# A change to a kernel

A Trainium2 kernel in raw Bass. Each change is traced through the code before it is run; then its result is given, and at the end why.

## The inputs

From the reference program:

~~~python
D_MODEL = 1024
BATCH = 1
SEQ = 512
DEPTH = 1
POOL_WIDTH = D_MODEL // 2
POOL_WINDOWS = (2, 4, 8, 16)
N_POOL_GROUPS = len(POOL_WINDOWS)
POOL_GROUP = POOL_WIDTH // N_POOL_GROUPS
HEAD_DIM = 64
N_HEADS = (D_MODEL // 2) // HEAD_DIM
N_KV = 2
HEADS_PER_KV = N_HEADS // N_KV
Q_WIDTH = N_HEADS * HEAD_DIM
KV_WIDTH = N_KV * HEAD_DIM
CMP_STRIDE = 16
CMP_BLOCK = 2 * CMP_STRIDE
CMP_HIDDEN = 4 * HEAD_DIM
SLC_BLOCK = 64
N_SELECT = 16
WINDOW = 512
Q_BLOCK = SLC_BLOCK
ALIBI_MAX = 8.0
MIX_SIZES = (POOL_WIDTH, Q_WIDTH, KV_WIDTH, KV_WIDTH, KV_WIDTH, KV_WIDTH, KV_WIDTH, KV_WIDTH, 3 * N_HEADS, 2 * D_MODEL)
MIX_IN = sum(MIX_SIZES)
V_SLOTS = (3, 5, 7)
D_FF = 2816
ALPHA = (2.0 * DEPTH) ** 0.25
BETA = (8.0 * DEPTH) ** -0.25
LN_EPS = 1e-5
NEG = -1e30
FORCE = 1e9
kernel_name = 'hybrid_pool_nsa_macaron_block'
~~~

The reference program's inputs, by name, type and shape:

~~~text
x: float32 [1, 512, 1024]
c: float32 [1, 1024]
ln_in_g: float32 [1024]
ln_in_b: float32 [1024]
w_ada: float32 [1, 1024, 9216]
b_ada: float32 [1, 9216]
ffn1_w_in: float32 [1, 1024, 5632]
ffn1_w_out: float32 [1, 2816, 1024]
ln1_g: float32 [1, 1024]
ln1_b: float32 [1, 1024]
w_mix_in: float32 [1, 1024, 3864]
pool_w: float32 [1, 4, 128, 128]
pool_scale: float32 [1, 512]
cmp_pos_k: float32 [1, 32, 64]
cmp_k_w1: float32 [1, 2048, 256]
cmp_k_w2: float32 [1, 256, 64]
cmp_pos_v: float32 [1, 32, 64]
cmp_v_w1: float32 [1, 2048, 256]
cmp_v_w2: float32 [1, 256, 64]
w_branch_a: float32 [1, 512, 1024]
w_branch_b: float32 [1, 512, 1024]
w_mix_out: float32 [1, 1024, 1024]
ln2_g: float32 [1, 1024]
ln2_b: float32 [1, 1024]
ffn2_w_in: float32 [1, 1024, 5632]
ffn2_w_out: float32 [1, 2816, 1024]
ln3_g: float32 [1, 1024]
ln3_b: float32 [1, 1024]
~~~

## The kernel

This version passes the check below. Parts that the changes do not touch are left out, as marked.

~~~python
import math
from contextlib import ExitStack
import numpy as np
import concourse.bass as bass
from concourse import mybir
F32 = mybir.dt.float32
F32R = mybir.dt.float32r
ALU = mybir.AluOpType
ACT = mybir.ActivationFunctionType
AX = mybir.AxisListType
P = 128
D = 1024
T = 512
KT = D // P
TT = T // P
F = 2816
FT = F // P
HEADS, HEAD = 8, 64
GROUPS = 2
HPG = HEADS // GROUPS
STRIDE = 16
N_CMP = T // STRIDE - 1
# ... lines 23 to 44 left out
C_BADA, C_LNG, C_LNB, C_PSCALE, C_C = 0, 72, 104, 136, 140
# ... lines 46 to 52 left out
TURN_BANK = [4, 5, 7]
# ... lines 54 to 57 left out
HALF = T // 2
GROUP = 4
LATE = {1: [7], 2: [5, 6, 7]}
GROUP_BANK = {1: [0, 1, 2, 3], 2: [2, 3, 4, 5]}
SUM_BANK = 6
ROW_BANK = {1: [7, 5], 2: [7, 1]}
LOW_BANK = {1: 4, 2: 0}
SUMS_AT, ROWS_AT = (4, 1), (13, 5)
Z0 = {1: 0, 2: 7, 3: 12}
ZH0 = {1: 0, 2: 2}
S0 = {1: 0, 2: 7, 3: 14}
QA0 = {1: 0, 2: 6, 3: 10}
Q0 = {1: 4, 2: 11, 3: 16}
LOW_DVE = [[0, 5], [0]]
LOW_POOL = [[k for k in range(KT) if k not in LOW_DVE[h]] for h in range(2)]
FIRST_LOADS = [("a", 0), ("p", 0), ("a", 1), ("p", 1), ("a", 2), ("a", 3), ("p", 2), ("a", 4), ("a", 5), ("p", 3),
# ... lines 74 to 80 stand in the diff
O_X = SBUF_BASE
O_HHI = O_X + 4 * KT * T
O_HLO = O_HHI + 4 * KT * T
O_RAW = O_HLO + 4 * KT * T
O_WHI = O_RAW + 2 * 4096
O_WLO = O_WHI + 4 * 4096
O_ADARAW = O_WLO + 4 * 4096
O_ACC = O_ADARAW + 3 * 2048
O_SCR = O_ACC + 3 * 4096
O_REGION = O_SCR + 4 * 2048
# ... lines 91 to 97 left out
def part(h):
    return slice(HALF * h, HALF * h + HALF)
# ... lines 100 to 106 left out
def build(nc, xT, cols, ada_w, ada1, ffn_in, ffn_out, mix_w, pool_w, branch_w, mixout_w,
          w1, w2, pos, ident_in, dist_in, cbias_in, cmask_in, icnt_in, out):
    with ExitStack() as ctx:
# ... lines 110 to 112 left out
        X = at("X", [P, KT, T], O_X)
        h_hi = at("h_hi", [P, KT, T], O_HHI, F32R)
        h_lo = at("h_lo", [P, KT, T], O_HLO, F32R)
# ... lines 116 to 120 left out
        scr = at("scr", [P, 4, T], O_SCR)
        hh = at("hh", [P, KT, T], O_ADARAW)
        hbuf = at("hbuf", [P, KT, T], O_REGION + 20480)
# ... lines 124 to 135 left out
        V = at("V", [P, 2, TT, P], R + 12288)
# ... lines 137 to 143 left out
        cbias = at("cbias", [P, TT, HEADS, N_CMP], R + 40960)
# ... lines 145 to 147 left out
        Pc = at("Pc", [P, TT, HEADS, CPAD], R + 51200)
        cmask = at("cmask", [P, TT, CPAD], R + 55296)
        G = at("G", [P, TT, 24], R + 55808)
# ... lines 151 to 159 left out
        tokens = at("tokens", [P, TT, D], O_HHI)
# ... lines 161 to 164 left out
        ident = at("ident", [P, P], o)
        ones = at("ones", [P, P], o + 512)
# ... lines 167 to 169 left out
        mod = at("mod", [P, 6, 8], o + 2432)
# ... lines 171 to 175 left out
        st = at("st", [P, 8, TT], o + 4352)
        colp = at("colp", [P, 24], o + 4480)
        inv = at("inv", [P, 4], o + 4576)
        assert o + 4592 <= 229376
        psum = ctx.enter_context(nc.psum_tensor("psum", [P, 8, T], F32))
        def bank(n, w=T):
            return psum[:, n, 0:w]
        def sem(name):
            return ctx.enter_context(nc.semaphore(name))
# ... lines 185 to 198 left out
        ada_used = sem("ada_used")
        ada_acc_start = sem("ada_acc_start")
        ada_cols = sem("ada_cols")
        ada_taken = sem("ada_taken")
        dve_chain = sem("dve_chain")
        act_chain = sem("act_chain")
        s_added = sem("s_added")
# ... lines 206 to 211 stand in the diff
        rows_copied = sem("rows_copied")
        pick_made = sem("pick_made")
        cpad_made = sem("cpad_made")
        x_summed = sem("x_summed")
        x_sums_taken = sem("x_sums_taken")
        x_stats = sem("x_stats")
        first_rows = sem("first_rows")
# ... lines 219 to 226 stand in the diff
        tokens_dve = sem("tokens_dve")
        turned_back = sem("turned_back")
        last_act = sem("last_act")
        last_dve = sem("last_dve")
        cmp_turned = sem("cmp_turned")
        cmp_hidden_T = sem("cmp_hidden_T")
        var_done = sem("var_done")
        std_done = sem("std_done")
        mod_ready = sem("mod_ready")
        scaled = sem("scaled")
        xhat_done = sem("xhat_done")
        h_made = sem("h_made")
        h_hi_done = sem("h_hi_done")
        h_split = sem("h_split")
# ... lines 241 to 248 left out
        z_done = sem("z_done")
# ... lines 250 to 300 left out
        ADA_CHUNK = {1: 2, "mix": 5, 2: 8}
# ... lines 302 to 310 left out
        def _(sp):
            def panel(p, src, width=1024, slot=None):
                need(sp, split_done, p - 1)
                sp.dma_start(raw[:, slot, 0:width], src).then_inc(raw_landed[slot], 16)
            def ada_unit(phase, step, q):
                u = ADA_BASE[phase] + N_ADA[phase] * step + q
                need(sp, ada_used, u - (2 if N_ADA[phase] == 6 else 1))
                col = (ADA_CHUNK[phase] + q // 2) * 1024 + (q % 2) * 512
                sp.dma_start(ada_raw[:, q % 3, :], ada_w[step, :, col:col + 512]).then_inc(
# ... lines 320 to 371 left out
            for i in range(4):
                sp.dma_start(X[:, 2 * i:2 * i + 2, :], xT[:, 2 * i:2 * i + 2, :]).then_inc(
# ... lines 374 to 399 left out
            def branch_panel(i):
                m, j = divmod(i, 3)
                if m < KT:
                    src = branch_w[m, :, :] if j == 2 else mix_w[k8 + 2 * m + j, :, :]
# ... lines 404 to 416 left out
            for m in range(KT):
# ... lines 418 to 421 left out
                sp.dma_start(out[m, :, :], X[:, m, :]).then_inc(out_stored, 16)
            sp.wait_ge(out_stored, 16 * KT)
        @block.gpsimd
        def _(gp):
            gp.memset(ones[:, :], 1.0).then_inc(memset_done, 1)
            gp.memset(cpad[:, :, :], 0.0).then_inc(memset_done, 1)
            gp.memset(inv[:, 0:2], 0.5 / D)
            gp.memset(inv[:, 2:4], 1.0 / D).then_inc(memset_done, 1)
            def split(p, slot):
                gp.wait_ge(split_hi, p + 1)
                gp.tensor_tensor(w_lo[:, slot, :], raw[:, slot % 2, :], w_hi[:, slot, :].bitcast(F32),
                                 ALU.subtract).then_inc(split_done, 1)
# ... lines 434 to 454 left out
            def normalize(u):
                for t in range(TT - 1):
# ... lines 457 to 461 left out
            def low(L, h, m):
                gp.wait_ge(h_hi_done, 8 + 16 * (L - 1) + 8 * h + m + 1)
                gp.tensor_tensor(h_lo[:, m, part(h)], hh[:, m, part(h)], h_hi[:, m, part(h)].bitcast(F32),
                                 ALU.subtract).then_inc(h_low_pool, 1)
# ... lines 466 to 493 left out
        def _(pe):
# ... lines 495 to 499 left out
            def panel_over_h(p, wslot, b, h_wait=None):
                pe.wait_ge(split_done, p + 1)
                for k in range(KT):
                    if h_wait is not None:
                        pe.wait_ge(h_split, h_wait + k + 1)
                    ins = product(bank(b), wslot, k, h_hi[:, k, :], h_lo[:, k, :], k == 0, k == KT - 1)
                ins.then_inc(panels_used, 1)
            def turn_modulation(s, b, taken):
                need(pe, ada_taken, taken)
                for m in range(8):
                    ins = pe.transpose(psum[:, b + m // 4, (m % 4) * P:(m % 4) * P + P],
                                       acc[:, s, m * P:(m + 1) * P], ident[:, :])
                ins.then_inc(ada_cols, 1)
            def first_modulation_rows(k):
# ... lines 514 to 517 left out
                if k >= 2:
                    pe.wait_ge(first_mod, k - 1)
# ... lines 520 to 524 left out
            def first_modulation_cols(k):
                b = 6 + k % 2
                pe.wait_ge(first_rows_taken, k + 1)
                for i in range(2):
                    ins = pe.matmul(psum[:, b, 2 * P + 2 * i:2 * P + 2 * i + 2], arow[:, k, P * i:P * i + P],
                                    ones[:, 0:2], start=True, stop=True)
                ins.then_inc(first_cols, 1)
            def first_norm():
                for m in range(KT):
# ... lines 534 to 536 left out
                    pe.matmul(psum[q:q + 32, 0, :], ones[:, 0:32], X[:, m, :], start=(m < 2), stop=(m >= 6))
                    pe.wait_ge(x_squared if m % 2 else sq_done, m // 2 + 1)
                    ins = pe.matmul(psum[64 + q:96 + q, 0, :], ones[:, 0:32], hbuf[:, m, :],
                                    start=(m < 2), stop=(m >= 6))
                ins.then_inc(x_summed, 1)
            def first_norm_columns():
                pe.wait_ge(pick_made, 5)
                pe.wait_ge(x_sums_taken, 1)
                for t in range(TT):
                    ins = pe.matmul(psum[:, 1, 2 * t:2 * t + 2], sqsum[:, t * P:(t + 1) * P], pick[:, :],
                                    start=True, stop=True)
                ins.then_inc(x_stats, 1)
            def first_norm_row(i):
                pe.wait_ge(stats_small, i + 1)
                for t in range(TT):
                    ins = pe.matmul(psum[:, 2 + i, t * P:(t + 1) * P], st[:, (0, 5)[i], t:t + 1].broadcast_to([P, P]),
# ... lines 553 to 561 stand in the diff
                    for m in tiles:
                        ins = pe.transpose(psum[:, 2 * t + m // 4, (m % 4) * P:(m % 4) * P + P],
# ... lines 564 to 577 stand in the diff
                            pe.wait_ge(var_done, 6)
                        turn(t, range(4 * half, 4 * half + 4)).then_inc(tokens_turned, 1)
                for m in range(KT):
                    half = m // 4
                    if m % 4 == 0:
                        pe.wait_ge(tokens_act, 2 * half + 2)
                        pe.wait_ge(tokens_dve, 2 * half + 2)
                    for t in range(TT):
                        ins = pe.transpose(psum[:, 2 * (m % 4) + half, t * P:(t + 1) * P],
                                           tokens[:, t, m * P:(m + 1) * P], ident[:, :])
                    ins.then_inc(turned_back, 1)
            def turned_sums(L, h):
                late = len(LATE[L])
                for i, added in enumerate((sum_half, q_half)):
                    pe.wait_ge(added, ZH0[L] + late * (h + 1))
                    for t in range(2):
                        to = HALF * i + P * t
                        ins = pe.transpose(psum[:, SUM_BANK, to:to + P], scr[:, i, HALF * h + P * t:HALF * h + P * t + P],
                                           ident[:, :])
                ins.then_inc(stats_ready, 1)
            def rows(L, h):
                pe.wait_ge(stats_small, 2 * L + h + 1)
                for i in range(2):
                    for t in range(2):
                        to = HALF * i + P * t
                        ins = pe.transpose(psum[:, ROW_BANK[L][h], to:to + P],
                                           st[:, (7, 6)[i], 2 * h + t:2 * h + t + 1].broadcast_to([P, P]), ident[:, :])
# ... lines 605 to 610 left out
            def group(L):
                p0 = (B_MIX, B_FFN2)[L - 1]
                for h in range(2):
                    for k in range(KT):
# ... lines 615 to 621 left out
                        for m in range(GROUP):
                            ins = product(psum[:, GROUP_BANK[L][m], part(h)], k // 2, GROUP * (k % 2) + m,
                                          h_hi[:, k, part(h)], h_lo[:, k, part(h)], k == 0, k == KT - 1)
# ... lines 625 to 628 left out
            def feed_forward(n):
# ... lines 630 to 635 left out
                if n == 1:
                    for i in range(FIRST * KT):
                        k, m = divmod(i, FIRST)
                        if m == 0:
                            pe.wait_ge(h_split, k + 1)
# ... lines 641 to 648 left out
                        ins = product(bank(m), (i // 8) % 4, i % 8, h_hi[:, k, :], h_lo[:, k, :], k == 0, k == KT - 1)
# ... lines 650 to 654 left out
                else:
                    group(2)
                    pe.wait_ge(xhat_done, 40)
                    for k in range(KT):
                        if k % 4 == 0:
                            pe.wait_ge(split_done, base + GROUP + k // 4 + 1)
                        for gu in range(2):
                            ins = product(bank(gu), k // 4, 2 * (k % 4) + gu, h_hi[:, k, :], h_lo[:, k, :],
# ... lines 663 to 673 left out
                zb = Z0[1 if n == 1 else 3]
                ada0 = 0 if n == 1 else 6
                def out_tiles(it):
                    for m4 in range(3 if it == 1 and n == 1 else 4):
# ... lines 678 to 680 left out
                        if not isinstance(it, int) or m >= 2:
                            pe.wait_ge(z_done, zb + m - 1)
# ... lines 683 to 696 left out
                if n == 1:
                    for h in range(2):
                        pe.wait_ge(z_done, 6 + h)
                        k = 0
                        for j, kn in enumerate(OUT_SPLIT):
                            if h == 0:
                                pe.wait_ge(split_done, ob + 21 + j + 1)
                            for kk in range(kn):
                                ins = product(psum[:, 5 - h, part(h)], 1 + j, kk, act_hi[:, k, part(h)],
                                              act_lo[:, k, part(h)], k == 0, k == FT - 1)
# ... lines 707 to 716 left out
            for i in range(WARM):
                pe.matmul(psum[:, 7, 0:P], ones[:, :], ones[:, :], start=True, stop=True)
            first_norm()
            first_norm_columns()
            first_modulation_rows(0)
            pe.wait_ge(ident_landed, 16)
            first_norm_row(0)
# ... lines 724 to 729 stand in the diff
                n = MIX8.index(name)
                if name in ("q1", "q2"):
                    pe.wait_ge(kv_blocks, 4 if name == "q1" else 8)
                elif n > KT:
                    pe.wait_ge(act_evac, n - 3)
                elif name == "u3":
                    pe.wait_ge(xhat_done, 24)
# ... lines 737 to 754 left out
            for t in range(TT):
                ins = pe.transpose(psum[:, 4, P * t:P * t + P], vT[:, 0, t * P:(t + 1) * P], ident[:, :])
# ... lines 757 to 760 left out
            for kt in range(HID_T):
                ins = pe.transpose(psum[:, 3, P * kt:P * kt + P], scr[:, 0, P * kt:P * kt + P], ident[:, :])
# ... lines 763 to 779 left out
            for t in range(TT):
                for j in range(HPG):
                    col = ((t % 2) * HPG + j) * 2 * N_CMP
                    ins = pe.matmul(psum[:, 6 + t // 2, col:col + 2 * N_CMP], qT[:, j, t * P:(t + 1) * P],
# ... lines 784 to 812 left out
            for t in range(TT):
# ... lines 814 to 826 left out
            for g in range(GROUPS):
                pe.wait_ge(poolout_split, g + 1)
                for t in range(TT):
# ... lines 830 to 839 left out
            def turn(u, i):
# ... lines 841 to 853 left out
                col = 0
# ... lines 855 to 925 left out
            for m in range(LATE[2][0]):
# ... lines 927 to 929 left out
                if m >= 2:
                    pe.wait_ge(z_done, Z0[2] + m - 1)
# ... lines 932 to 939 left out
            for h in range(2):
                for i, m in enumerate(LATE[2]):
                    p = B_MIXOUT + m
                    if h == 0 and i < 2:
                        pe.wait_ge(z_done, Z0[2] + m - 1)
# ... lines 945 to 948 left out
                    for k in range(KT):
                        ins = product(psum[:, (m + h) % 2, part(h)], p % 4, k, mixed_hi[:, k, part(h)],
                                      mixed_lo[:, k, part(h)], k == 0, k == KT - 1)
# ... lines 952 to 957 left out
        def _(act):
            chain = [0]
            def link(ins):
                chain[0] += 1
                ins.then_inc(act_chain, 1)
                act.wait_ge(act_chain, chain[0])
# ... lines 964 to 976 left out
            def square(L, m):
                act.wait_ge(z_done, Z0[L] + m + 1)
                if m >= 2:
                    act.wait_ge(q_added, QA0[L] + max(m - 2, 1))
                act.activation(scr[:, 2 + m % 2, :], X[:, m, :], ACT.Square).then_inc(sq_done, 1)
# ... lines 982 to 985 left out
            def norm():
# ... lines 987 to 990 left out
                def make_h(m):
                    act.wait_ge(xhat_done, m + 1)
                    act.wait_ge(first_mod, m + 1)
                    act.activation(hbuf[:, m, :], X[:, m, :], ACT.Identity,
                                   bias=mod[:, 1, m:m + 1], scale=mod[:, 0, m:m + 1]).then_inc(h_made, 1)
                def make_hi(m):
                    act.wait_ge(h_made, m)
# ... lines 998 to 1007 stand in the diff
                for m in range(KT):
                    for p in FIRST_SPLITS[m]:
                        split(p, p % 4, loads_of(p))
                        todo[0] += 1
                    if m + 1 < KT:
                        make_h(m + 1)
                        make_hi(m + 1)
# ... lines 1015 to 1019 left out
            def scale_x(L, m):
                act.wait_ge(xhat_done, (8, 24, 40)[L] if L else m + 1)
                act.activation(X[:, m, :], X[:, m, :], ACT.Identity,
                               bias=mod[:, 3, m:m + 1], scale=mod[:, 2, m:m + 1]).then_inc(x_scaled, 1)
            def square_half(L, i, h):
# ... lines 1025 to 1027 left out
                if m < KT - 1:
                    act.wait_ge(q_added, QA0[L] + m - 2)
                to = psum[:, ROW_BANK[L][h], 0:HALF] if m == KT - 1 else scr[:, 2 + m % 2, part(h)]
                act.activation(to, X[:, m, part(h)], ACT.Square).then_inc(sq_half, 1)
            def norm_halves(L):
# ... lines 1033 to 1038 left out
                def make_first(h):
                    act.wait_ge(xhat_done, 8 + 16 * (L - 1) + 8 * h + 1)
                    act.activation(h_hi[:, 0, part(h)], X[:, 0, part(h)], ACT.Identity,
                                   bias=mod[:, 1, 0:1], scale=mod[:, 0, 0:1]).then_inc(h_hi_done, 1)
                def make(h, m):
                    act.wait_ge(xhat_done, 8 + 16 * (L - 1) + 8 * h + m + 1)
                    to = psum[:, LOW_BANK[L], 0:HALF] if m in LOW_DVE[h] else hh[:, m, part(h)]
                    act.activation(to, X[:, m, part(h)], ACT.Identity,
                                   bias=mod[:, 1, m:m + 1], scale=mod[:, 0, m:m + 1]).then_inc(h_made, 1)
                    act.wait_ge(h_made, 7 + 14 * (L - 1) + 7 * h + m)
                    act.activation(h_hi[:, m, part(h)], to, ACT.Copy).then_inc(h_hi_done, 1)
# ... lines 1050 to 1077 left out
                    make(1, m)
                split_before(p0 + 2)
                if L == 1:
                    act.dma_start(cmask[:, :, :], cmask_in[:, :, :]).then_inc(mixc_landed, 16)
                    act.dma_start(dist[:, :], dist_in[:, :]).then_inc(mixc_landed, 16)
                for m in range(4):
                    scale_x(L, m)
                split_before(p0 + 3)
# ... lines 1086 to 1096 stand in the diff
                for half in range(2):
                    for t in TOKEN_ACT:
                        act.wait_ge(tokens_turned, 4 * half + t + 1)
                        act.activation(tokens[:, t, 512 * half:512 * half + 512], bank(2 * t + half), ACT.Identity,
                                       bias=st[:, 7, t:t + 1], scale=st[:, 5, t:t + 1]).then_inc(tokens_act, 1)
                act.wait_ge(mod_ready, 4)
                for m in LAST_ACT:
                    act.wait_ge(turned_back, m + 1)
                    act.activation(X[:, m, :], bank(2 * (m % 4) + m // 4), ACT.Identity,
                                   bias=mod[:, 3, m:m + 1], scale=mod[:, 2, m:m + 1]).then_inc(last_act, 1)
            def feed_forward(n):
                base, cb = in_base(n), chunk_base(n)
                def chunk(it, c2, b=None):
                    c = 2 * it + c2
                    if not (isinstance(c, int) and c == 0):
                        act.wait_ge(hidden_made, cb + c)
                        act.activation(act_hi[:, c - 1, :] if isinstance(c, int) else
                                       act_hi[:, bass.ds(c - 1, 1), :].rearrange("p o t -> p (o t)"),
                                       scr[:, 1 - c2, :], ACT.Copy).then_inc(act_hi_done, 1)
# ... lines 1116 to 1119 left out
                    act.activation(scr[:, c2, :], bank(2 * c2 if b is None else b), ACT.Tanh,
                                   scale=0.5).then_inc(tanh_done, 1)
# ... lines 1122 to 1149 left out
                act.activation(act_hi[:, FT - 1, :], scr[:, (FT - 1) % 2, :], ACT.Copy).then_inc(act_hi_done, 1)
            act.dma_start(colv[:, :], cols[:, :]).then_inc(cols_landed, 16)
            act.dma_start(ident[:, :], ident_in[:, :]).then_inc(ident_landed, 16)
            act.wait_ge(cols_landed, 16)
            act.activation(cact[:, :], colv[:, C_C:C_C + 8], ACT.Tanh, scale=0.5).then_inc(c_tanh, 1)
            act.preload_act_table(ACT.Sqrt)
            for m in range(0, KT, 2):
                act.wait_ge(x_landed[m // 2], 16)
                act.activation(hbuf[:, m, :], X[:, m, :], ACT.Square).then_inc(sq_done, 1)
# ... lines 1159 to 1173 left out
            def take_q(j):
                wait_used(taken(f"q{j}"))
                act.activation(qT[:, j, :], bank(MIX_BANK[f"q{j}"]), ACT.Copy, scale=HEAD ** -0.5).then_inc(act_evac, 1)
# ... lines 1177 to 1185 left out
            act.activation(vT[:, 0, :], bank(MIX_BANK["gate"]), ACT.Tanh, scale=0.5).then_inc(act_evac, 1)
# ... lines 1187 to 1194 left out
            sq = scr[:, 1, 0:256]
            act.activation(sq, hb, ACT.Square).then_inc(cmp_sq, 1)
            act.wait_ge(cmp_arg, 1)
            act.activation(sq, sq, ACT.Tanh, scale=GELU_A).then_inc(cmp_tanh, 1)
# ... lines 1199 to 1217 left out
            def take_turned(u, i):
# ... lines 1219 to 1224 left out
                src = bank(TURN_BANK[i % 3], w * len(heads)).rearrange("p (h c) -> p h c", c=w)
                act.activation(dst, src, ACT.Copy).then_inc(turned_act, 1)
# ... lines 1227 to 1236 left out
            for g in range(4):
                act.wait_ge(pool_mixed, g + 1) if g < 3 else act.wait_ge(panels_used, taken("poolw"))
                act.activation(pool_hi[:, g, :], bank(4 + g), ACT.Copy,
                               scale=colv[:, C_PSCALE + g:C_PSCALE + g + 1]).then_inc(poolout_hi, 1)
# ... lines 1241 to 1263 left out
            for m in range(KT):
                b = 4 * (m % 2)
                for q in range(2):
# ... lines 1267 to 1269 left out
                    act.activation(tab[:, m % 2, q, :], bank(b + q), ACT.Tanh, scale=0.5).then_inc(br_tanh, 1)
# ... lines 1271 to 1288 left out
        def _(dve):
            chain = [0]
            def link(ins):
                chain[0] += 1
                ins.then_inc(dve_chain, 1)
                dve.wait_ge(dve_chain, chain[0])
            summed = [0]
            def sums(L, m):
# ... lines 1297 to 1301 left out
                dve.wait_ge(z_done, Z0[L] + m + 1)
                a = X[:, 0, :] if m == 1 else scr[:, 0, :]
                dve.tensor_tensor(scr[:, 0, :], a, X[:, m, :], ALU.add).then_inc(s_added, 1)
            def squares(L, m):
                dve.wait_ge(sq_done, Q0[L] + m + 1)
                if m > 1:
                    dve.wait_ge(q_added, QA0[L] + m - 1)
                a = scr[:, 2, :] if m == 1 else scr[:, 1, :]
                dve.tensor_tensor(scr[:, 1, :], a, scr[:, 2 + m % 2, :], ALU.add).then_inc(q_added, 1)
            def modulation(b, chunk):
                for i in range(2):
                    ins = dve.tensor_reduce(colp[:, 4 * i:4 * i + 4],
                                            bank(b + i).rearrange("p (m c) -> p m c", c=P), AX.X, ALU.add)
                link(ins)
                dve.tensor_tensor(ada[:, 8 * chunk:8 * chunk + 8], colp[:, 0:8],
                                  colv[:, C_BADA + 8 * chunk:C_BADA + 8 * chunk + 8],
                                  ALU.add).then_inc(ada_taken, 1)
            def norm_columns(L):
                g = colv[:, C_LNG + 8 * L:C_LNG + 8 * L + 8]
                b = colv[:, C_LNB + 8 * L:C_LNB + 8 * L + 8]
                if L < 3:
                    sh = ada[:, 24 * L:24 * L + 8]
                    sc = ada[:, 24 * L + 8:24 * L + 16]
                    link(dve.tensor_scalar(mod[:, 5, :], sc, 1.0, None, ALU.add))
                    dve.scalar_tensor_tensor(mod[:, 0, :], mod[:, 5, :], -0.5, g, ALU.mult, ALU.mult)
                    link(dve.tensor_tensor(mod[:, 1, :], mod[:, 5, :], b, ALU.mult))
                    dve.tensor_scalar(mod[:, 2, :], g, -0.5 * ALPHA, None, ALU.mult)
                    dve.tensor_scalar(mod[:, 3, :], b, ALPHA, None, ALU.mult)
                    dve.tensor_tensor(mod[:, 1, :], mod[:, 1, :], sh, ALU.add).then_inc(mod_ready, 1)
                else:
                    dve.tensor_scalar(mod[:, 2, :], g, -0.5, None, ALU.mult)
                    dve.tensor_scalar(mod[:, 3, :], b, 1.0, None, ALU.mult).then_inc(mod_ready, 1)
            def first_norm():
                stats = psum[:, 1, :]
                dve.wait_ge(x_stats, 1)
                dve.tensor_copy(st[:, 0, :], stats[:, 0:2 * TT:2]).then_inc(stats_small, 1)
                dve.wait_ge(stats_small, 1)
                link(dve.tensor_tensor(st[:, 2, :], stats[:, 0:2 * TT:2], st[:, 0, :], ALU.mult))
                link(dve.tensor_tensor(stats[:, 16:20], stats[:, 1:2 * TT:2], st[:, 2, :], ALU.subtract))
                dve.tensor_scalar(stats[:, 20:24], stats[:, 16:20], 0.0, EPS, ALU.max, ALU.add).then_inc(var_done, 1)
                dve.wait_ge(std_done, 1)
                link(dve.reciprocal(st[:, 6, :], stats[:, 24:28]))
                link(dve.tensor_tensor(stats[:, 28:32], stats[:, 20:24], st[:, 6, :], ALU.mult))
                link(dve.tensor_tensor(stats[:, 32:36], stats[:, 28:32], st[:, 6, :], ALU.mult))
# ... lines 1346 to 1362 stand in the diff
                link(dve.tensor_tensor(st[:, 6, :], st[:, 5, :], st[:, 5, :], ALU.mult))
                link(dve.tensor_tensor(st[:, 6, :], st[:, 6, :], st[:, 3, :], ALU.mult))
                dve.scalar_tensor_tensor(st[:, 5, :], st[:, 6, :], 3.0, st[:, 5, :], ALU.subtract,
                                         ALU.mult).then_inc(stats_small, 1)
            def late_bank(L, i, h):
                return 5 - h if L == 1 else (LATE[L][i] + h) % 2
            def late_part(L, i):
                m = LATE[L][i]
# ... lines 1371 to 1373 left out
                dve.tensor_tensor(scr[:, 0, :], scr[:, 0, :], X[:, m, :], ALU.add).then_inc(s_added, 1)
            def late_tile(L, i, h):
# ... lines 1376 to 1383 left out
                dve.scalar_tensor_tensor(X[:, m, part(h)], psum[:, late_bank(L, i, h), part(h)], mod[:, 4, m:m + 1],
                                         X[:, m, part(h)], ALU.mult, ALU.add).then_inc(z_half, 1)
            def late_sum(L, i, h):
# ... lines 1387 to 1389 left out
                dve.scalar_tensor_tensor(scr[:, 0, part(h)], psum[:, late_bank(L, i, h), part(h)], mod[:, 4, m:m + 1],
                                         scr[:, 0, part(h)], ALU.mult, ALU.add).then_inc(sum_half, 1)
            def late_square(L, i, h):
# ... lines 1393 to 1397 left out
                else:
                    dve.wait_ge(q_added, QA0[L] + LATE[L][0] - 1)
                src = psum[:, ROW_BANK[L][h], 0:HALF] if m == KT - 1 else scr[:, 2 + m % 2, part(h)]
                dve.tensor_tensor(scr[:, 1, part(h)], src, scr[:, 1, part(h)], ALU.add).then_inc(q_half, 1)
            def variance(L, h):
                ts = slice(2 * h, 2 * h + 2)
                stats = psum[:, ROW_BANK[L][h], 0:16]
                dve.wait_ge(stats_ready, 2 * (L - 1) + h + 1)
                dve.wait_ge(q_half, ZH0[L] + len(LATE[L]) * (h + 1))
                link(dve.tensor_reduce(stats[:, 0:4].rearrange("p (i t) -> p i t", i=2),
                                       bank(SUM_BANK).rearrange("p (i t c) -> p i t c", i=2, c=P), AX.X, ALU.add))
                link(dve.tensor_scalar(st[:, 7, ts], stats[:, 0:2], 1.0 / D, None, ALU.mult))
                link(dve.scalar_tensor_tensor(st[:, 2, ts], stats[:, 0:2], 1.0 / D, st[:, 7, ts], ALU.mult, ALU.mult))
                link(dve.scalar_tensor_tensor(stats[:, 6:8], stats[:, 2:4], 1.0 / D, st[:, 2, ts],
                                              ALU.mult, ALU.subtract))
                dve.tensor_scalar(stats[:, 8:10], stats[:, 6:8], 0.0, EPS, ALU.max, ALU.add).then_inc(var_done, 1)
            def factor(L, h):
# ... lines 1415 to 1417 left out
                link(dve.reciprocal(st[:, 5, ts], stats[:, 10:12]))
                link(dve.tensor_tensor(stats[:, 12:14], stats[:, 8:10], st[:, 5, ts], ALU.mult))
                link(dve.tensor_tensor(stats[:, 14:16], stats[:, 12:14], st[:, 5, ts], ALU.mult))
                dve.scalar_tensor_tensor(st[:, 6, ts], stats[:, 14:16], 3.0, st[:, 5, ts], ALU.subtract,
                                         ALU.mult).then_inc(stats_small, 1)
            def normalize(L, h, m):
# ... lines 1424 to 1426 left out
                dve.tensor_tensor(X[:, m, part(h)], X[:, m, part(h)], psum[:, b, 0:HALF], ALU.subtract).then_inc(scaled, 1)
                dve.wait_ge(scaled, n)
                dve.tensor_tensor(X[:, m, part(h)], X[:, m, part(h)], psum[:, b, HALF:], ALU.mult).then_inc(xhat_done, 1)
            def first_h(L, h):
                dve.wait_ge(mod_ready, L + 1)
                dve.wait_ge(xhat_done, 8 + 16 * (L - 1) + 8 * h + 1)
                link(dve.tensor_scalar(psum[:, LOW_BANK[L] if h else SUM_BANK, 0:HALF], X[:, 0, part(h)],
                                       mod[:, 0, 0:1], mod[:, 1, 0:1], ALU.mult, ALU.add))
            def low(L, h, k):
                dve.wait_ge(h_hi_done, 8 + 16 * (L - 1) + 8 * h + k + 1)
                src = psum[:, SUM_BANK if k == 0 and h == 0 else LOW_BANK[L], 0:HALF]
                dve.tensor_tensor(h_lo[:, k, part(h)], src, h_hi[:, k, part(h)].bitcast(F32),
                                  ALU.subtract).then_inc(h_low_dve, 1)
# ... lines 1440 to 1486 left out
            def last_tokens():
                dve.wait_ge(stats_small, 2 * 3 + 2)
# ... lines 1489 to 1497 left out
                for m in range(KT):
                    if m not in LAST_ACT:
                        dve.wait_ge(turned_back, m + 1)
                        dve.tensor_scalar(X[:, m, :], bank(2 * (m % 4) + m // 4), mod[:, 2, m:m + 1],
                                          mod[:, 3, m:m + 1], ALU.mult, ALU.add).then_inc(last_dve, 1)
            def ada_unit(phase, step, q):
# ... lines 1504 to 1512 left out
                else:
                    dve.wait_ge(ada_used, u - N_ADA[phase] + 1)
                    dve.scalar_tensor_tensor(a, ada_raw[:, q % 3, :], sc, a, ALU.mult, ALU.add).then_inc(ada_used, 1)
            def feed_forward(n):
                base, cb = in_base(n), chunk_base(n)
                def lo(c, b):
# ... lines 1519 to 1524 left out
                    dve.tensor_tensor(lo_, scr[:, b, :], hi.bitcast(F32), ALU.subtract).then_inc(act_split, 1)
                def chunk(it, c2, with_ada, b=None):
# ... lines 1527 to 1531 left out
                    dve.scalar_tensor_tensor(scr[:, c2, :], scr[:, c2, :], 1.0, bank(b0),
                                             ALU.add, ALU.mult).then_inc(gated, 1)
# ... lines 1534 to 1541 left out
                    dve.tensor_tensor(scr[:, c2, :], scr[:, c2, :], bank(b0 + 1), ALU.mult).then_inc(hidden_made, 1)
# ... lines 1543 to 1556 left out
            def residual(L, gate_chunk, factor, used):
# ... lines 1558 to 1560 left out
                tiles = LATE[L][0] if L < 3 else KT
                for m in range(tiles):
# ... lines 1563 to 1567 left out
                    if m == 0:
                        dve.wait_ge(ada_taken, cols0 + 1)
                        link(dve.tensor_scalar(mod[:, 4, :], ada[:, 8 * gate_chunk:8 * gate_chunk + 8], factor,
# ... lines 1571 to 1577 left out
                    dve.scalar_tensor_tensor(X[:, m, :], bank(y_bank + m % 2), mod[:, 4, m:m + 1], X[:, m, :],
                                             ALU.mult, ALU.add).then_inc(z_done, 1)
# ... lines 1580 to 1582 left out
                if L < 3:
                    squares(L, tiles - 1)
            dve.memset(pick[:, :], 0.0).then_inc(pick_made, 1)
            dve.wait_ge(pick_made, 1)
            for q in range(4):
                dve.memset(pick[32 * q:32 * q + 1, q // 2:q // 2 + 1], 1.0 / D).then_inc(pick_made, 1)
            dve.wait_ge(c_tanh, 1)
            link(dve.scalar_tensor_tensor(cact[:, :], cact[:, :], 1.0, colv[:, C_C:C_C + 8], ALU.add, ALU.mult))
# ... lines 1591 to 1594 left out
            link(dve.tensor_scalar(first_b[:, :], colv[:, C_BADA + 8:C_BADA + 16], 1.0, None, ALU.add))
            link(dve.tensor_scalar(mod[:, 4, :], g0, -0.5, None, ALU.mult))
            dve.tensor_scalar(mod[:, 2, :], g0, -0.5 * ALPHA, None, ALU.mult)
            dve.tensor_scalar(mod[:, 3, :], b0, ALPHA, None, ALU.mult).then_inc(mod_ready, 1)
            for m in range(1, KT, 2):
                dve.wait_ge(x_landed[m // 2], 16)
                dve.tensor_tensor(hbuf[:, m, :], X[:, m, :], X[:, m, :], ALU.mult).then_inc(x_squared, 1)
            dve.wait_ge(x_summed, 1)
            dve.tensor_copy(sqsum[:, :], bank(0)).then_inc(x_sums_taken, 1)
            def first_columns(k):
                dve.wait_ge(first_cols, k + 1)
                shift_, scale_ = psum[:, 6 + k % 2, 2 * P:2 * P + 1], psum[:, 6 + k % 2, 2 * P + 2:2 * P + 3]
                link(dve.scalar_tensor_tensor(mod[:, 5, k:k + 1], scale_, first_b[:, k:k + 1], b0[:, k:k + 1],
                                              ALU.add, ALU.mult))
                dve.scalar_tensor_tensor(mod[:, 0, k:k + 1], scale_, first_b[:, k:k + 1], mod[:, 4, k:k + 1],
                                         ALU.add, ALU.mult)
                dve.scalar_tensor_tensor(mod[:, 1, k:k + 1], shift_, colv[:, C_BADA + k:C_BADA + k + 1],
# ... lines 1612 to 1618 stand in the diff
                    dve.wait_ge(rows_ready, 1)
                else:
                    dve.wait_ge(rows_copied, 2)
                dve.tensor_tensor(X[:, m, :], X[:, m, :], scr[:, 2, :] if m else bank(2),
                                  ALU.subtract).then_inc(scaled, 1)
# ... lines 1624 to 1644 stand in the diff
            ob1 = B_FFN1 + IN_PANELS
            residual(1, 2, 0.25, lambda m: ob1 + 3 * m + 3)
            norm_halves(1)
            def taken(name):
                return B_MIX + MIX.index(name) + 1
            dve.wait_ge(h_low_pool, low_ready(1, 1, 7)[1])
            for i in range(4):
# ... lines 1652 to 1656 left out
            for kv, name in enumerate(("kc", "vc")):
                dve.wait_ge(panels_used, B_MIX + GROUP)
                for half in range(2):
                    for r in range(2):
                        for g in range(GROUPS):
                            src = psum[64 * g:64 * g + 64, kv, r:T:2].rearrange("p (n i) -> p i n", i=8)
# ... lines 1663 to 1666 left out
                            ins = dve.tensor_tensor(dst, src, pp, ALU.add)
                            if r == 1:
                                ins.then_inc(kv_blocks, 1)
            for g, w in enumerate(WINDOWS):
# ... lines 1671 to 1675 left out
                link(dve.tensor_tensor(s[:, 1:528], u[:, 1:528], u[:, 0:527], ALU.add))
                step = 2
                cur, oth = s, scr[:, 2:4, :].rearrange("p a t -> p (a t)")
                while step < w:
                    lo_ = 2 * step - 1
                    link(dve.tensor_tensor(oth[:, lo_:528], cur[:, lo_:528], cur[:, lo_ - step:528 - step], ALU.add))
# ... lines 1682 to 1685 left out
                link(dve.scalar_tensor_tensor(s[:, 16:528], cur[:, 16:528], 1.0 / w, u[:, 16:528],
                                              ALU.mult, ALU.subtract))
                dve.tensor_tensor(s[:, 16:32], head, u[:, 16:32], ALU.subtract).then_inc(pool_delta, 1)
                if g >= 1:
                    dve.wait_ge(pool_hi_done, g)
                    dve.tensor_tensor(pool_lo[:, g - 1, :], pads[:, 2 + (g - 1) % 2, 16:528],
                                      pool_hi[:, g - 1, :].bitcast(F32), ALU.subtract).then_inc(pool_split, 1)
            dve.wait_ge(pool_hi_done, 4)
            dve.tensor_tensor(pool_lo[:, 3, :], pads[:, 3, 16:528],
                              pool_hi[:, 3, :].bitcast(F32), ALU.subtract).then_inc(pool_split, 1)
            hb = psum[:, 2, 0:256]
            sq = scr[:, 1, 0:256]
            dve.wait_ge(cmp_sq, 1)
            link(dve.tensor_scalar(sq, sq, GELU_B, 1.0, ALU.mult, ALU.add))
# ... lines 1700 to 1702 left out
            dve.scalar_tensor_tensor(scr[:, 0, 0:256], sq, 1.0, hb, ALU.add, ALU.mult).then_inc(cmp_act, 1)
# ... lines 1704 to 1716 left out
            dve.tensor_scalar(G[:, :, :], gt, 0.5, 0.5, ALU.mult, ALU.add).then_inc(gates_taken, 1)
            Pv = Pc[:, :, :, 0:N_CMP]
            dve.wait_ge(mixc_landed, 16 * 5)
            for t in range(TT):
                dve.wait_ge(cmp_scored, t // 2 + 1)
                col = (t % 2) * HEADS * N_CMP
                src = psum[:, 6 + t // 2, col:col + HEADS * N_CMP].rearrange("p (j g n) -> p g j n", g=2, n=N_CMP)
                last = dve.tensor_tensor(Pc[:, t, :, 0:N_CMP].rearrange("p (g j) n -> p g j n", g=2), src,
                                         cbias[:, t, :, :].rearrange("p (g j) n -> p g j n", g=2), ALU.add)
            link(last)
            link(dve.tensor_reduce(cst[:, 0, :], Pv, AX.X, ALU.max))
            def over_blocks(v):
                return v.rearrange("p (h o) -> p h o", o=1).broadcast_to([P, TT * HEADS, N_CMP])
            Pm = Pc[:, :, :, :].rearrange("p t h n -> p (t h) n")[:, :, 0:N_CMP]
            dve.tensor_tensor(Pm, Pm, over_blocks(cst[:, 0, :]), ALU.subtract).then_inc(cmp_shifted, 1)
            def shift(u, t):
# ... lines 1733 to 1739 left out
                for hd in range(2):
                    n = 8 * u + 2 * t + hd
                    dve.tensor_tensor_reduce(Pr[:, u % 2, hd, P_OFF[t]:P_OFF[t] + w], bank(b + hd, w),
                                             abias[j % 2][:, hd, T - w:T], -1.0, 1e30, ALU.add, ALU.min,
                                             nmax[:, n:n + 1]).then_inc(shifted, 1)
            def scales(u, part):
# ... lines 1746 to 1760 left out
            def take_turned(u, i):
# ... lines 1762 to 1767 left out
                src = bank(TURN_BANK[i % 3], w * len(heads)).rearrange("p (h c) -> p h c", c=w)
                dve.tensor_copy(dst, src).then_inc(turned_dve, 1)
            def take_heads(j):
                dve.wait_ge(o_hi_done, j + 1)
                dve.tensor_tensor(o_lo[:, j, :], bank(O_BANK), o_hi[:, j, :].bitcast(F32),
                                  ALU.subtract).then_inc(o_split, 1)
# ... lines 1774 to 1786 left out
            for g in range(4):
                dve.wait_ge(poolout_hi, g + 1)
                dve.scalar_tensor_tensor(pool_lo[:, g, :], bank(4 + g), colv[:, C_PSCALE + g:C_PSCALE + g + 1],
                                         pool_hi[:, g, :].bitcast(F32), ALU.mult, ALU.subtract).then_inc(poolout_split, 1)
# ... lines 1791 to 1812 left out
            def mixed_lo_part(m):
                dve.wait_ge(br_hi, m + 1)
                dve.tensor_tensor(mixed_lo[:, m, :], tab[:, m % 2, 0, :], mixed_hi[:, m, :].bitcast(F32),
                                  ALU.subtract).then_inc(br_split, 1)
            for m in range(KT):
# ... lines 1818 to 1821 left out
                for q in range(2):
                    dve.wait_ge(br_tanh, 2 * m + q + 1)
                    dve.scalar_tensor_tensor(tab[:, m % 2, q, :], tab[:, m % 2, q, :], 1.0, bank(b + 2 + q),
                                             ALU.add, ALU.mult).then_inc(br_gated, 1)
                dve.wait_ge(br_gated, 2 * m + 2)
                dve.tensor_tensor(tab[:, m % 2, 0, :], tab[:, m % 2, 0, :], tab[:, m % 2, 1, :],
                                  ALU.add).then_inc(br_mixed, 1)
# ... lines 1829 to 1902 left out
    ins = {}
    for name in arrays:
        arrays[name] = np.ascontiguousarray(arrays[name])
        ins[name] = nc.dram_tensor(f"in_{name}", arrays[name].shape, F32, kind="ExternalInput").ap()
# ... lines 1907 to 1912 left out
~~~

## The check

Each version is built for the chip and then run in the instruction-level simulator with its race detector on. The run must end, and the outputs must be finite and agree with the reference within bounds. A version can fail by a data race, a semaphore race, a deadlock, NaN or inf, wrong values, a read of memory that it has not written, or a refusal by the build. The simulator fills memory that was never written with NaN and refuses most reads of bytes that still belong to an earlier tile.

## Change 1, to the kernel above

~~~diff
--- before.py
+++ after.py
@@ -74,7 +74,7 @@
                ("a", 6), ("a", 7), ("p", 4), ("p", 5), ("p", 6)]
 FIRST_SPLITS = [[1], [2], [3], [4], [], [5], [6], []]
 AHEAD = 2
-WARM = 10
+WARM, WARM_AGAIN = 10, 5
 TOKEN_ACT = [1, 3]
 LAST_ACT = [0, 2, 4, 6]
 SBUF_BASE = 16512
@@ -206,6 +206,8 @@
         q_added = sem("q_added")
         sq_done = sem("sq_done")
         x_squared = sem("x_squared")
+        h0_made = sem("h0_made")
+        h0_hi = sem("h0_hi")
         stats_ready = sem("stats_ready")
         stats_small = sem("stats_small")
         rows_ready = sem("rows_ready")
@@ -219,8 +221,9 @@
         first_rows_taken = sem("first_rows_taken")
         first_cols = sem("first_cols")
         first_mod = sem("first_mod")
-        last_turned = sem("last_turned")
-        mean_squared = sem("mean_squared")
+        last_columns = sem("last_columns")
+        sq_last = sem("sq_last")
+        q_last = sem("q_last")
         tokens_turned = sem("tokens_turned")
         shift_made = sem("shift_made")
         tokens_act = sem("tokens_act")
@@ -553,9 +556,9 @@
                                     ident[:, :], start=True, stop=True)
                 ins.then_inc(rows_ready, 1)
             def last_norm():
-                def columns(col, src):
-                    for t in range(TT):
-                        ins = pe.matmul(psum[:, 6, col + 2 * t:col + 2 * t + 2], src[:, t * P:(t + 1) * P], inv[:, 2:4],
+                def columns(b, col, src, tiles=range(TT)):
+                    for t in tiles:
+                        ins = pe.matmul(psum[:, b, col + 2 * t:col + 2 * t + 2], src[:, t * P:(t + 1) * P], inv[:, 2:4],
                                         start=True, stop=True)
                     return ins
                 def turn(t, tiles):
@@ -564,14 +567,12 @@
                                            X[:, m, t * P:(t + 1) * P], ident[:, :])
                     return ins
                 pe.wait_ge(s_added, S0[3] + 6)
-                columns(0, scr[:, 0, :])
+                columns(6, 0, scr[:, 0, :]).then_inc(stats_ready, 1)
                 pe.wait_ge(z_done, Z0[3] + 8)
-                for b in (5, 7):
-                    for t in range(TT):
-                        ins = pe.transpose(psum[:, b, t * P:(t + 1) * P], X[:, KT - 1, t * P:(t + 1) * P], ident[:, :])
-                    ins.then_inc(last_turned, 1)
-                pe.wait_ge(q_added, QA0[3] + 6)
-                columns(2 * TT, scr[:, 1, :]).then_inc(stats_ready, 1)
+                columns(7, 0, X[:, KT - 1, :]).then_inc(last_columns, 1)
+                for h in range(2):
+                    pe.wait_ge(q_last, h + 1)
+                    columns(6, 2 * TT, scr[:, 1, :], (2 * h, 2 * h + 1)).then_inc(last_columns, 1)
                 for half in range(2):
                     for t in range(TT):
                         if half == 0 and t == 3:
@@ -724,6 +725,8 @@
             first_modulation_cols(0)
             first_norm_row(1)
             first_modulation_rows(1)
+            for i in range(WARM_AGAIN):
+                pe.matmul(psum[:, 4, 0:P], ones[:, :], ones[:, :], start=True, stop=True)
             feed_forward(1)
             pidx = {name: B_MIX + i for i, name in enumerate(MIX)}
             def k8_panel(name):
@@ -998,10 +1001,11 @@
                     act.activation(h_hi[:, m, :], hbuf[:, m, :], ACT.Copy).then_inc(h_hi_done, 1)
                 act.wait_ge(scaled, 1)
                 act.activation(scr[:, 2, :], bank(2), ACT.Copy).then_inc(rows_copied, 1)
-                act.wait_ge(xhat_done, 1)
                 act.wait_ge(first_mod, 1)
-                act.activation(h_hi[:, 0, :], X[:, 0, :], ACT.Identity,
-                               bias=mod[:, 1, 0:1], scale=mod[:, 0, 0:1]).then_inc(h_hi_done, 1)
+                for h in range(2):
+                    act.wait_ge(h0_made, h + 1)
+                    act.activation(h_hi[:, 0, part(h)], psum[:, 5, part(h)], ACT.Identity,
+                                   bias=mod[:, 1, 0:1]).then_inc(h_hi_done if h else h0_hi, 1)
                 act.activation(scr[:, 3, :], bank(3), ACT.Copy).then_inc(rows_copied, 1)
                 first_row(1)
                 todo[0] = 1
@@ -1086,11 +1090,10 @@
                 for m in range(4, KT):
                     scale_x(L, m)
             def last_norm():
-                act.wait_ge(last_turned, 1)
+                act.wait_ge(z_done, Z0[3] + 8)
                 act.wait_ge(q_added, QA0[3] + 6)
-                act.activation(scr[:, 3, :], bank(5), ACT.Square).then_inc(sq_done, 1)
-                act.wait_ge(stats_small, 2 * 3 + 1)
-                act.activation(st[:, 2, :], st[:, 0, :], ACT.Square).then_inc(mean_squared, 1)
+                for h in range(2):
+                    act.activation(scr[:, 3, part(h)], X[:, KT - 1, part(h)], ACT.Square).then_inc(sq_last, 1)
                 act.wait_ge(var_done, 6)
                 act.activation(st[:, 4, :], st[:, 3, :], ACT.Sqrt).then_inc(std_done, 1)
                 act.wait_ge(shift_made, 1)
@@ -1346,17 +1349,18 @@
                 dve.scalar_tensor_tensor(st[:, 5, :], stats[:, 32:36], 3.0, st[:, 6, :], ALU.subtract,
                                          ALU.mult).then_inc(stats_small, 1)
             def last_norm():
-                dve.wait_ge(last_turned, 2)
-                link(dve.tensor_reduce(st[:, 1, :], bank(7).rearrange("p (t c) -> p t c", c=P), AX.X, ALU.add))
                 dve.wait_ge(stats_ready, 5)
-                dve.scalar_tensor_tensor(st[:, 0, :], st[:, 1, :], 1.0 / D, psum[:, 6, 0:2 * TT:2], ALU.mult,
-                                         ALU.add).then_inc(stats_small, 1)
-                dve.wait_ge(sq_done, Q0[3] + 8)
-                link(dve.tensor_reduce(st[:, 6, :], scr[:, 3, :].rearrange("p (t c) -> p t c", c=P), AX.X, ALU.add))
-                link(dve.scalar_tensor_tensor(st[:, 1, :], st[:, 6, :], 1.0 / D, psum[:, 6, 2 * TT:4 * TT:2],
-                                              ALU.mult, ALU.add))
-                dve.wait_ge(mean_squared, 1)
-                link(dve.tensor_tensor(st[:, 3, :], st[:, 1, :], st[:, 2, :], ALU.subtract))
+                link(dve.tensor_copy(st[:, 1, :], psum[:, 6, 0:2 * TT:2]))
+                for h in range(2):
+                    dve.wait_ge(sq_last, h + 1)
+                    dve.tensor_tensor(scr[:, 1, part(h)], scr[:, 1, part(h)], scr[:, 3, part(h)],
+                                      ALU.add).then_inc(q_last, 1)
+                dve.wait_ge(last_columns, 1)
+                dve.tensor_tensor(st[:, 0, :], st[:, 1, :], psum[:, 7, 0:2 * TT:2], ALU.add).then_inc(stats_small, 1)
+                dve.wait_ge(stats_small, 2 * 3 + 1)
+                link(dve.tensor_tensor(st[:, 2, :], st[:, 0, :], st[:, 0, :], ALU.mult))
+                dve.wait_ge(last_columns, 3)
+                link(dve.tensor_tensor(st[:, 3, :], psum[:, 6, 2 * TT:4 * TT:2], st[:, 2, :], ALU.subtract))
                 dve.tensor_scalar(st[:, 3, :], st[:, 3, :], 0.0, EPS, ALU.max, ALU.add).then_inc(var_done, 1)
                 dve.wait_ge(std_done, 6)
                 link(dve.reciprocal(st[:, 5, :], st[:, 4, :]))
@@ -1612,7 +1616,7 @@
                                          mod[:, 5, k:k + 1], ALU.add, ALU.add).then_inc(first_mod, 1)
             def first_low(L, k):
                 dve.wait_ge(h_hi_done, 8 * L + k + 1)
-                dve.tensor_tensor(h_lo[:, k, :], hbuf[:, k, :] if k else bank(5), h_hi[:, k, :].bitcast(F32),
+                dve.tensor_tensor(h_lo[:, k, :], hbuf[:, k, :], h_hi[:, k, :].bitcast(F32),
                                   ALU.subtract).then_inc(h_split, 1)
             def first_tile(m):
                 if m == 0:
@@ -1624,21 +1628,30 @@
                 if m == 0:
                     first_columns(0)
                     dve.wait_ge(rows_ready, 2)
+                    dve.wait_ge(scaled, 1)
+                    dve.wait_ge(first_mod, 1)
+                    for h in range(2):
+                        dve.scalar_tensor_tensor(psum[:, 5, part(h)], X[:, 0, part(h)], mod[:, 0, 0:1],
+                                                 psum[:, 3, part(h)], ALU.mult, ALU.mult).then_inc(h0_made, 1)
+                    for h in range(2):
+                        dve.wait_ge(h_hi_done if h else h0_hi, 1)
+                        ins = dve.scalar_tensor_tensor(h_lo[:, 0, part(h)], psum[:, 5, part(h)], mod[:, 1, 0:1],
+                                                       h_hi[:, 0, part(h)].bitcast(F32), ALU.add, ALU.subtract)
+                    ins.then_inc(h_split, 1)
                 dve.wait_ge(scaled, m + 1)
                 dve.tensor_tensor(X[:, m, :], X[:, m, :], scr[:, 3, :] if m else bank(3),
                                   ALU.mult).then_inc(xhat_done, 1)
             first_norm()
             first_tile(0)
-            dve.wait_ge(xhat_done, 1)
-            dve.wait_ge(first_mod, 1)
-            link(dve.tensor_scalar(bank(5), X[:, 0, :], mod[:, 0, 0:1], mod[:, 1, 0:1], ALU.mult, ALU.add))
-            first_low(0, 0)
             first_tile(1)
             first_columns(1)
+            first_low(0, 1)
+            first_tile(2)
             for m in range(1, KT):
-                if m + 1 < KT:
-                    first_tile(m + 1)
-                first_low(0, m)
+                if m > 1:
+                    if m + 1 < KT:
+                        first_tile(m + 1)
+                    first_low(0, m)
                 if m + 1 < KT:
                     first_columns(m + 1)
             feed_forward(1)
~~~

### Trace

1. Hunks in order.
 - `WARM, WARM_AGAIN = 10, 5`: a new constant.
 - Semaphores `h0_made`, `h0_hi`, `last_columns`, `sq_last`, `q_last` are added; `last_turned` and `mean_squared` go.
 - PE `last_norm`: `columns` gains a bank and a tile list. Bank 6 takes the sums, bank 7 takes X tile 7, and bank 6 columns 8..15 take squares in two halves. The transposes into banks 5 and 7 go.
 - PE start: five matmuls into bank 4.
 - ACT first norm: `h_hi[:, 0]` is now made in halves from `psum[:, 5, part(h)]`. The `xhat_done` wait goes.
 - ACT `last_norm`: two half squares of X tile 7 into `scr[:, 3]`.
 - DVE `last_norm`: copy of sums, half adds into `scr[:, 1]`, mean from bank 7, variance from bank 6.
 - DVE `first_low` loses its bank 5 case. `first_tile(0)` gains the bank 5 products and `h_lo[:, 0]`. The start loop is reordered.

2. Warm-up. The five matmuls read `ones` and write bank 4, columns 0..127. The same queue already used `ones` for WARM and for the sums. Bank 4's next printed writer is PE itself, and matmuls complete in program order. No printed ACT or DVE access uses bank 4 at this point. The left-out `feed_forward` lines may name banks, but the writer is still PE.

3. Could the new start order deadlock? DVE runs `first_columns(0)` (first_mod = 1), then waits for rows_ready 2, scaled 1 and first_mod 1. It then issues two products, raising h0_made to 1 and 2. ACT has passed scaled 1 and first_mod 1, neither of which needs a later DVE step. It answers h0_made 1 with h0_hi 1, and h0_made 2 with h_hi_done 1. DVE then finishes `h_lo[:, 0]`, h_split = 1 and xhat_done = 1. ACT copies bank 3, rows_copied = 2, and `first_tile(1)` goes on. `first_columns(1)` needs ACT's `first_row(1)`, which follows that copy. `first_low(0, 1)` needs h_hi_done 2, so `make_h(1)` needs xhat_done 2 and first_mod 2, both issued before it. Middle trip m = 3: `first_tile(4)`, `first_low(0, 3)`, `first_columns(4)`. Last trip m = 7: only `first_low(0, 7)`. Counts end at 8. No cycle is printed.

4. Arithmetic of tile 0. With `X = x - mean`, the product is `X * mod0 * row3`. ACT adds `mod[:, 1, 0:1]`, and DVE computes product + bias - h_hi. This equals the old affine form of xhat. Each DVE op has one PSUM tensor input (bank 3, then bank 5) and outputs fp32 to PSUM, which is legal. `X[:, 0]` is multiplied by bank 3 only afterwards, so xhat is still produced once.

5. Bank 5 ordering, the riskiest access. The writer is
`dve.scalar_tensor_tensor(psum[:, 5, part(h)], ...).then_inc(h0_made, 1)` for h = 0, 1. The reader is ACT: `act.wait_ge(h0_made, h + 1)` then `act.activation(h_hi[:, 0, part(h)], psum[:, 5, part(h)], ...)`.
 First trip: h0_made reaches 1 when DVE's columns 0..255 are done. ACT may start reading those columns at once. DVE's next instruction, with no wait between, writes columns 256..511 of the same bank 5 on the same 128 partitions. The bytes are disjoint, but each column is 4 bytes, so both halves sit in one 2 KiB bank. The Trainium skill's PSUM page says any two different engines on one bank and quadrant at the same time collide, disjoint columns included, and that the guard must be by bank. Does another wait hold ACT back to h0_made 2? ACT's other waits here are scaled 1 and first_mod 1, both met before DVE issues either product. Nothing does.

6. The second half of the exchange. h0_hi 1 lets DVE read bank 5 columns 0..255, while ACT, once h0_made is 2, reads columns 256..511. DVE's line waits only for h0_hi. These are two readers of one bank with no order, and the same page counts reads against reads.

7. Bank 3. The old ACT copy `scr[:, 3, :]` from `bank(3)` came after `act.wait_ge(xhat_done, 1)`, hence after DVE's last read of bank 3. That wait is removed. Now, after h_hi_done 1, ACT reads bank 3, while DVE finishes `h_lo` and then issues `X[:, 0] * bank(3)` into xhat_done. ACT no longer waits for that. This is a third unordered pair in one bank. By contrast the bank 2 copy keeps `act.wait_ge(scaled, 1)`, which orders it after DVE's read of bank 2.

8. End of the kernel. stats_ready goes from 4 to 5 after the bank 6 sums. DVE copies them and links. ACT squares after z_done and q_added QA0[3]+6, so `scr[:, 3]` is free and `scr[:, 1]` is complete before sq_last. DVE adds half 0, q_last 1, and PE writes bank 6 columns 8..11; half 1 gives 12..15. DVE's read of bank 6 was linked before q_last, and its next read waits for last_columns 3. Its bank 7 read waits for last_columns 1, while PE is in bank 6. Token turns into banks 6 and 7 for t = 3 come after PE's guard on var_done 6 at half 0, which follows DVE's reads. The mean is sums/D plus tile 7/D, and the variance is mean square minus squared mean, as before. Here the banks are kept apart.

9. Weighing. Deadlock, shapes, operand rules and values hold on the printed lines. What stays open is the start: bank 5 written by DVE while ACT reads its other half, then read by both, and bank 3 read by both. The first pair is met first, and the handshake practically invites the overlap, since ACT is released exactly as DVE begins its second half. The doubt is whether the detector compares whole banks or only bytes, because no bytes overlap. Since a PSUM bank conflict counts as a race, the forecast is a race report on bank 5 between DVE's second `h0` product and ACT's first `h_hi` half.

Verdict before the run: it fails with a data race (chance of passing: 33 in 100).

### Result

The version failed with a data race.

~~~text
PsumBankConflict: PSUM bank conflict (core 0): Activation READ(psum) and the earlier DVE WRITE(psum) both use PSUM bank 5, partitions 0-31, and nothing orders them: the earlier instruction is DVE instruction #31 and engine Activation is only synchronized with DVE instructions through #30.
Prior Instruction I-6928 : DVE TensorScalarPtr out=[dt.float32@psum_set+2816:[[4096, 128], [1, 256]]] in=[dt.float32@X_49_set+256:[[4096, 128], [1, 256]], dt.float32@mod_111_set:[[48, 128], [1, 1]], dt.float32@psum_set+1792:[[4096, 128], [1, 256]]] op0=AluOpType.mult reverse0=False op1=AluOpType.mult reverse1=False apply_transpose=False is_tensor_scalar_addr=False is_scalar_tensor_tensor=True is_tensor_tensor_scan=False negate_second_output=False  update:S[h0_made]++1
Current Instruction I-5690 : ACT Activation wait:S[h0_made]>=1 out=[dt.float32r@h_hi_50_set:[[4096, 128], [1, 256]]] in=[dt.float32@psum_set+2560:[[4096, 128], [1, 256]], dt.float32@mod_111_set+8:[[48, 128], [1, 1]], 1, 0] func=ActivationFunctionType.Identity  update:S[h0_hi]++1
~~~

## Trying a fix

Step 5 found it: DVE's write at `psum_set+2816` is the second half product, and ACT's read at `psum_set+2560`, released by `h0_made` 1, shares bank 5. The repair needs one bank per half, plus `xhat_done` order before the bank 3 copy (step 7).

~~~diff
--- before.py
+++ after.py
@@ -1005,6 +1005,7 @@
                 for h in range(2):
                     act.wait_ge(h0_made, h + 1)
-                    act.activation(h_hi[:, 0, part(h)], psum[:, 5, part(h)], ACT.Identity,
+                    act.activation(h_hi[:, 0, part(h)], psum[:, 5 - 5 * h, part(h)], ACT.Identity,
                                    bias=mod[:, 1, 0:1]).then_inc(h_hi_done if h else h0_hi, 1)
+                act.wait_ge(xhat_done, 1)
                 act.activation(scr[:, 3, :], bank(3), ACT.Copy).then_inc(rows_copied, 1)
                 first_row(1)
@@ -1632,9 +1633,9 @@
                     dve.wait_ge(first_mod, 1)
                     for h in range(2):
-                        dve.scalar_tensor_tensor(psum[:, 5, part(h)], X[:, 0, part(h)], mod[:, 0, 0:1],
+                        dve.scalar_tensor_tensor(psum[:, 5 - 5 * h, part(h)], X[:, 0, part(h)], mod[:, 0, 0:1],
                                                  psum[:, 3, part(h)], ALU.mult, ALU.mult).then_inc(h0_made, 1)
                     for h in range(2):
                         dve.wait_ge(h_hi_done if h else h0_hi, 1)
-                        ins = dve.scalar_tensor_tensor(h_lo[:, 0, part(h)], psum[:, 5, part(h)], mod[:, 1, 0:1],
+                        ins = dve.scalar_tensor_tensor(h_lo[:, 0, part(h)], psum[:, 5 - 5 * h, part(h)], mod[:, 1, 0:1],
                                                        h_hi[:, 0, part(h)].bitcast(F32), ALU.add, ALU.subtract)
                     ins.then_inc(h_split, 1)
~~~

Half 0 stays in bank 5 and half 1 moves to bank 0, which DVE emptied into `sqsum` and which PE likely rewrites only after `h_split` 1. `h0_made`, `h0_hi` and `h_hi_done` then order each bank. The restored `xhat_done` wait needs only ACT steps already issued, so it closes no cycle. The risks are a left-out use of bank 0 and a fault hidden in the rebuilt last norm; both look small. Chance of passing: 80 in 100.

The patched version passed the check.

The run confirms that the patched version meets every check (it was not run on a chip). The patch cures the fault: each half has its own bank, so the early start on half 0 stays. It gives up the overlap of ACT's bank 3 copy with DVE's last instructions on tile 0. The forecast guessed at left-out lines for bank 0, and marked that as likely. The bank 3 wait was not tested alone.

## Why change 1 failed

The deciding rule is in the Trainium skill's PSUM page: two engines on one bank and quadrant at once collide even at disjoint columns, with an error status and possibly wrong data. Before the change, ACT made `h_hi[:, 0, :]` from `X[:, 0, :]` in SBUF, so of the two engines only DVE used bank 5 there, and the `xhat_done` wait ordered bank 3. A chip would be exposed whenever the accesses overlap (not run).

The trace in hindsight. Step 5 decided it, and what it says of `scaled` 1 and `first_mod` 1 holds: both are met before either product is issued. One detail of step 4 is false: it says that each DVE op outputs fp32 to PSUM, but only the two products do. The second pair of ops reads bank 5 and writes `h_lo[:, 0, part(h)]`, which is in SBUF. That is legal too, and the forecast does not rest on it.

Step 9's doubt, whether the detector compares banks or bytes, is settled: it reported the conflict although the columns are disjoint.

The read pairs of steps 6 and 7 are not in the message. The patched version has neither: separate banks remove the first and the `xhat_done` wait the second. Whether the checker would have reported them is not run.

Step 3's need of `first_columns(1)` for `first_row(1)`, and step 2's remark on `feed_forward`, rest on left-out lines.

To carry over. When one PSUM tile is split into column halves so that a second engine starts on the first half early, check the banks rather than the columns: waits must order each engine's accesses to that bank, on the same 32-partition quadrants, against the other engine's, or each half needs its own bank. When a wait is dropped, check every later access it also ordered, here among others the copy of bank 3.
